# A change to a kernel

A Trainium2 kernel in raw Bass. Each change is traced through the code before it is run; then its result is given, and at the end why.

## The inputs

From the reference program:

~~~python
D_MODEL = 1024
BATCH = 1
SEQ = 1024
DEPTH = 2
DEC_BATCH = 8
DEC_SEQ = 4
PAST_LEN = 1024
PAGE_SIZE = 128
N_MIXERS = 2
N_SWA_LAYERS = (DEPTH + 1) // 2
N_MLA_LAYERS = DEPTH // 2
SWA_HEADS = 16
SWA_KV_HEADS = 4
SWA_GROUP = SWA_HEADS // SWA_KV_HEADS
SWA_HEAD_DIM = 64
WINDOW = 128
SWA_BLOCK = WINDOW
MLA_HEADS = 16
MLA_Q_LORA = 384
MLA_KV_LORA = 256
MLA_NOPE = 64
MLA_ROPE = 32
MLA_V = 64
MLA_Q_BLOCK = 128
ROPE_THETA = 10000.0
N_GROUPS = 8
EXPERTS_PER_GROUP = 8
N_EXPERTS = N_GROUPS * EXPERTS_PER_GROUP
TOP_K = 2
D_EXPERT = 256
MOE_BLOCK = 128
RMS_EPS = 1e-6
NEG_INF = -1e30
kernel_name = 'hybrid_swa_mla_hmoe_step'
~~~

The reference program's inputs, by name, type and shape:

~~~text
x_prompt: float32 [1, 1024, 1024]
x_sample: float32 [8, 4, 1024]
cache_swa_k: float32 [1, 8, 128, 4, 64]
cache_swa_v: float32 [1, 8, 128, 4, 64]
cache_mla_latent: float32 [1, 80, 128, 256]
cache_mla_krope: float32 [1, 80, 128, 32]
page_table: int32 [8, 8]
norm_attn: float32 [2, 1024]
norm_ffn: float32 [2, 1024]
norm_final: float32 [1024]
swa_w_qkv: float32 [1, 1024, 1536]
swa_b_qkv: float32 [1, 1536]
swa_sinks: float32 [1, 16]
swa_w_o: float32 [1, 1024, 1024]
swa_b_o: float32 [1, 1024]
mla_w_dqkv: float32 [1, 1024, 672]
mla_norm_q: float32 [1, 384]
mla_norm_kv: float32 [1, 256]
mla_w_uq: float32 [1, 384, 1536]
mla_w_uk: float32 [1, 256, 16, 64]
mla_w_uv: float32 [1, 256, 16, 64]
mla_w_o: float32 [1, 1024, 1024]
moe_w_group: float32 [2, 1024, 8]
moe_b_group: float32 [2, 8]
moe_w_expert: float32 [2, 1024, 64]
moe_b_expert: float32 [2, 64]
moe_w_gate: float32 [2, 64, 1024, 256]
moe_w_up: float32 [2, 64, 1024, 256]
moe_w_down: float32 [2, 64, 256, 1024]
~~~

## The kernel

This version passes the check below. Parts that the changes do not touch are left out, as marked.

~~~python
from contextlib import ExitStack
import numpy as np
import concourse.bass as bass
from concourse import mybir
F32 = mybir.dt.float32
I32 = mybir.dt.int32
ACT = mybir.ActivationFunctionType
ALU = mybir.AluOpType
AX = mybir.AxisListType
P = 128
D = 1024
SEQ = 1024
# ... lines 13 to 44 left out
EPS = 1e-6
# ... lines 46 to 103 left out
def wait_if(eng, sem, n):
    if not isinstance(n, int) or n > 0:
        eng.wait_ge(sem, n)
# ... lines 107 to 110 left out
    def __init__(self, eng, sem, per_tile=0):
        self.eng, self.sem, self.per_tile, self.base, self.n = eng, sem, per_tile, 0, 0
# ... lines 113 to 122 left out
class Phase:
# ... lines 124 to 130 left out
    def sb(self, name, shape, dt=F32):
        return self.stack.enter_context(self.nc.sbuf_tensor(self.tag + name, shape, dt))
    def ps(self, name, shape, dt=F32):
        return self.stack.enter_context(self.nc.psum_tensor(self.tag + name, shape, dt))
# ... lines 135 to 139 left out
def swa_attention_phase(nc, io, dram, cst, space, outer):
    ident = cst["ident"]
# ... lines 142 to 144 left out
    with ExitStack() as stack:
# ... lines 146 to 163 left out
        with ExitStack() as inner:
# ... lines 165 to 169 left out
            ss, ms, rms, rstd = (c.sb(n, [P, 2, 1]) for n in ("ss", "ms", "rms", "rstd"))
# ... lines 171 to 186 left out
            sq_done, ms_done, rms_done, h_done = (c.sem(n) for n in ("sq_done", "ms_done", "rms_done", "h_done"))
# ... lines 188 to 193 left out
            block = inner.enter_context(nc.Block(no_gpsimd_drain=True))
# ... lines 195 to 203 left out
            @block.sync
            def _(eng):
                xp = io["x_prompt"][0].rearrange("(t p) d -> t p d", p=P)
                eng.dma_start(x[:, 0, :], xp[0]).then_inc(x_in[0], 16)
                eng.dma_start(ident[:], io["c_ident"]).then_inc(ident_in, 16)
                wv = io["swa_w_qkv"][0].rearrange("(p c) n -> p c n", c=KC)
                for n in (2, 0, 1):
                    for k in range(0, KC, 2):
                        cols = slice(512 * n, 512 * n + 512)
                        eng.dma_start(w[:, k:k + 2, cols], wv[:, k:k + 2, cols]).then_inc(w_in[n], 16)
                    if n == 2:
                        eng.dma_start(x[:, 1, :], xp[1]).then_inc(x_in[1], 16)
                others = ("before", "iota", "causal", "rope", "valid", "aid", "rank")
                for n in others:
                    eng.dma_start(cst[n][:], io["c_" + n]).then_inc(const_in, 16)
                y = dram["expert_rows"].rearrange("(t k) d -> t k d", k=2)
                eng.wait_ge(zeroed, 1)
                for k in range(2):
                    eng.dma_start(y[SEQ + NS:ROWS, k], zeros[0:P - NS, :]).then_inc(stored, 16)
                eng.dma_start(dram["x0"][NS:P, :], zeros[0:P - NS, :]).then_inc(stored, 16)
                eng.dma_start(dram["x0"][0:NS, :], io["x_sample"].rearrange("b t d -> (b t) d")).then_inc(stored, 16)
                for t in range(2, TILES):
                    if t == 4:
                        eng.dma_start(kc[:], io["cache_swa_k"][0].rearrange("b w g d -> w b (g d)")).then_inc(cache_in, 16)
                        eng.dma_start(vc[:], io["cache_swa_v"][0].rearrange("b w g d -> w b (g d)")).then_inc(cache_in, 16)
                        eng.dma_start(sbias[:], io["c_swa_sample_bias"]).then_inc(cache_in, 16)
                        eng.dma_start(owner[:], io["c_swa_owner"]).then_inc(cache_in, 16)
                    eng.wait_ge(h_done, t - 1)
                    if t == PT:
                        eng.wait_ge(stored, 64)
                    eng.dma_start(x[:, t % 2, :], xp[t] if t < PT else dram["x0"][:]).then_inc(x_in[t % 2], 16)
                eng.wait_ge(klast_done, 1)
                eng.dma_start(io["o_swa_k_prompt"][0, 0].rearrange("w g d -> w (g d)"), klast[:, 0, :]).then_inc(kv_out, 16)
                eng.wait_ge(kv_done, 2 * PT)
                eng.dma_start(io["o_swa_v_prompt"][0, 0].rearrange("w g d -> w (g d)"), v[:, (PT - 1) % 3, :]).then_inc(kv_out, 16)
                eng.wait_ge(kv_out, 32)
                eng.wait_ge(const_in, 16 * len(others))
            @block.gpsimd
            def _(eng):
                eng.memset(cst["ones"][:], 1.0).then_inc(first_done, 1)
                eng.memset(kT[:, 2], 0.0).then_inc(first_done, 1)
                eng.memset(v[:, 2, :], 0.0).then_inc(first_done, 1)
                eng.memset(zeros[:], 0.0).then_inc(zeroed, 1)
            @block.scalar
            def _(eng):
# ... lines 249 to 254 left out
                def norm(t):
                    sl = t % 2
                    eng.wait_ge(x_in[sl], 16 * (t // 2) + 16)
                    wait_if(eng, sq_done, t)
                    eng.activation(junk[:], x[:, sl, :], ACT.Square, accum_out=ss[:, sl, :]).then_inc(sq_done, 1)
# ... lines 260 to 328 left out
            @block.vector
            def _(eng):
                ch = Chain(eng, chain)
                def norm(t):
                    sl = t % 2
                    eng.wait_ge(sq_done, t + 1)
                    eng.tensor_scalar(ms[:, sl, :], ss[:, sl, :], 1.0 / D, EPS, ALU.mult, ALU.add).then_inc(ms_done, 1)
                    eng.wait_ge(rms_done, t + 1)
                    ch.link(eng.reciprocal(rstd[:, sl, :], rms[:, sl, :]))
                    if t:
                        eng.wait_ge(t_made, rounds["h1", t - 1] + 1)
                    eng.scalar_tensor_tensor(out=h[:], in0=x[:, sl, :], scalar=rstd[:, sl, :],
# ... lines 341 to 428 left out
            @block.tensor
            def _(eng):
                def h_turn(t, half):
# ... lines 432 to 434 left out
                    for k in range(4):
                        ins = eng.transpose(ps_t[:, P * k:P * k + P], h[:, 4 * half + k::KC], ident[:])
                    ins.then_inc(t_made, 1)
                def q_turn(t, half):
# ... lines 439 to 441 left out
                    for k in range(4):
                        a = P * (4 * half + k)
                        ins = eng.transpose(ps_t[:, P * k:P * k + P], q[:, a:a + P], ident[:])
                    ins.then_inc(t_made, 1)
                def k_turn(t):
                    eng.wait_ge(kv_done, 2 * t + 2)
                    eng.wait_ge(t_done, rounds["k", t])
                    for g in range(KVH):
                        ins = eng.transpose(ps_t[:, P * g:P * g + P], kdup[:, g].rearrange("p a d -> p (a d)"), ident[:])
                    ins.then_inc(t_made, 1)
                def r_turn(t, half):
                    eng.wait_ge(rden_done, 2 * t + half + 1)
                    eng.wait_ge(t_done, rounds[f"r{half}", t])
                    for k in range(4):
                        ins = eng.transpose(ps_t[:, P * k:P * k + P], rdw[:, half, 2 * k:2 * k + 2].rearrange("p s d -> p (s d)"), ident[:])
# ... lines 457 to 496 left out
                def turn(m):
                    eng.wait_ge(p_done, 2 * m + 2)
                    wait_if(eng, pT_done, m)
                    for j in range(2):
                        for b in range(2):
                            ins = eng.transpose(ps_p[:, 2 * j + b, :], p[:, m % 2, j, WIN * b:WIN * b + WIN], ident[:])
# ... lines 503 to 532 left out
                for t in range(PT):
                    step = 0
                    for i in range(PAIRS):
# ... lines 536 to 541 left out
                        for _ in range(SHARE[i]):
# ... lines 543 to 564 left out
def swa_sample_attention(nc, io, dram, cst, oT_all, w_o, stack, q, klast, v, sink, cached, ps_t, ps_q, ps_s, ps_p, ps_o):
    ident = cst["ident"]
    NK = WIN + NT
    kc, vc, bias, owner, cache_in = cached
    with ExitStack() as inner:
# ... lines 570 to 586 left out
        block = inner.enter_context(nc.Block())
        @block.sync
        def _(eng):
            for b in range(NB):
                eng.dma_start(vn[:, b, :], v[NT * b:NT * b + NT, PT % 3, :]).then_inc(vn_in, 16)
            for n in range(2):
                for k in range(0, KC, 2):
                    cols = slice(512 * n, 512 * n + 512)
                    eng.dma_start(w_o[:, k:k + 2, cols], io["swa_w_o"][0].rearrange("(c p) n -> p c n", p=P)[:, k:k + 2, cols]).then_inc(wo_in, 16)
            for name, src, new in (("k", "cache_swa_k", klast[:, 1, :]), ("v", "cache_swa_v", v[:, PT % 3, :])):
                dst = io[f"o_swa_{name}_sample"][0].rearrange("b w g d -> b w (g d)")
                eng.dma_start(dst[:, 0:WIN - NT, :], io[src][0].rearrange("b w g d -> b w (g d)")[:, NT:, :]).then_inc(outs, 16)
                for b in range(NB):
                    eng.dma_start(dst[b, WIN - NT:, :], new[NT * b:NT * b + NT, :]).then_inc(outs, 16)
            eng.wait_ge(outs, 16 * 2 * (1 + NB))
            eng.wait_ge(wo_in, 16 * KC)
        @block.scalar
        def _(eng):
            for n in range(4):
                eng.wait_ge(kT_made, n + 1)
                eng.copy(kT[:, 2 * n:2 * n + 2, :, 0:WIN], banks[n].rearrange("p (b g w) -> p b g w", b=2, g=2)).then_inc(kT_done, 1)
            eng.wait_ge(nm_done, 1)
            for b in range(NB):
                eng.activation(s[:, b, :], s[:, b, :], ACT.Exp, bias=nm[:, b:b + 1], accum_out=den[:, b:b + 1]).then_inc(p_done, 1)
            eng.activation(es[:], es[:], ACT.Exp).then_inc(es_done, 1)
        @block.vector
        def _(eng):
# ... lines 614 to 658 left out
        @block.tensor
        def _(eng):
            for h in range(HEADS):
                ins = eng.transpose(flat[0:HD, NS * h:NS * h + NS], q[0:NS, HD * h:HD * h + HD], ident[0:NS, 0:NS])
            ins.then_inc(q_made, 1)
            for g in range(KVH):
                ins = eng.transpose(ps_p[0:HD, 0, NS * g:NS * g + NS], klast[0:NS, 1, HD * g:HD * g + HD], ident[0:NS, 0:NS])
            ins.then_inc(q_made, 1)
            eng.wait_ge(cache_in, 64)
            for n in range(4):
                for i in range(4):
                    ins = eng.transpose(banks[n][:, P * i:P * i + P], kc[:, 2 * n + i // 2, P * (i % 2):P * (i % 2) + P], ident[:])
                ins.then_inc(kT_made, 1)
            eng.wait_ge(q_done, KVH)
            eng.wait_ge(kn_done, KVH)
            for b in range(NB):
                if b % 3 == 0:
                    eng.wait_ge(kT_done, min(4, b // 2 + 2))
                a = (b % 3) * NK
                for g in range(KVH):
                    r = slice(HD * (g % 2), HD * (g % 2) + HD)
                    ins = eng.matmul(banks[b // 3][32 * g:32 * g + 32, a:a + NK], qs[r, b, g // 2, :], kT[r, b, g // 2, :], start=True, stop=True)
                if b in (2, 5, 7):
                    ins.then_inc(s_made, 1)
            for half in range(2):
                for i in range(4):
                    b = 4 * half + i
                    eng.wait_ge(p_done, b + 1)
                    eng.transpose((ps_t[:] if half else ps_p[:].rearrange("p a j -> p (a j)"))[:, P * i:P * i + P], s[:, b, 0:WIN], ident[:])
                    ins = eng.transpose((flat if half else ps_q[:])[0:NT, P * i:P * i + P], s[:, b, WIN:], ident[:])
                ins.then_inc(pT_made, 1)
            eng.wait_ge(vn_in, 16 * NB)
            for b in range(NB):
                if b % 4 == 0:
                    eng.wait_ge(pT_done, b // 2 + 2)
                out = banks[b // 2][:, KVW * (b % 2):KVW * (b % 2) + KVW]
                eng.matmul(out, pT[:, b, :], vc[:, b, :], start=True, stop=False)
                ins = eng.matmul(out, pnT[:, b, :], vn[:, b, :], start=False, stop=True)
            ins.then_inc(o_made, 1)
            eng.wait_ge(o_done, KVH)
            for n in range(4):
                ins = eng.transpose(ps_p[:, n, :], o[:, 2 * n:2 * n + 2, :].rearrange("p b d -> p (b d)"), ident[:])
            ins.then_inc(oT_made, 1)
def tail_phase(nc, io, dram, cst, layer, space, lg, gates):
    ident = cst["ident"]
# ... lines 704 to 711 left out
    with ExitStack() as stack:
        c = Phase(nc, stack, f"m{layer}_")
# ... lines 714 to 716 left out
        ss = c.sb("ss", [P, 2, 2])
        ms, rms, rstd = (c.sb(n, [P, 2, 1]) for n in ("ms", "rms", "rstd"))
# ... lines 719 to 750 left out
        run = c.sb("run", [P, 2, NE])
# ... lines 752 to 761 left out
        ps_v = c.ps("ps_v", [P, 512])
# ... lines 763 to 765 left out
        (yo_made, biased, x1_done, sq_done, ms_done, rms_done, ho_done, hoT_made, hoT_done, r_made, r_done, oh_done, cum_made,
         tbl_in, tbl_made, toks_done, rows_done, exp_in, exp_done, chain) = (c.sem(n) for n in (
             "yo_made", "biased", "x1_done", "sq_done", "ms_done", "rms_done", "ho_done", "hoT_made", "hoT_done", "r_made", "r_done",
# ... lines 769 to 786 left out
        block = stack.enter_context(nc.Block(no_gpsimd_drain=True))
# ... lines 788 to 796 left out
        @block.sync
        def _(eng):
# ... lines 799 to 844 left out
        @block.gpsimd
        def _(eng):
# ... lines 847 to 892 left out
        @block.scalar
        def _(eng):
# ... lines 895 to 905 left out
            for i, t in enumerate(ORDER):
# ... lines 907 to 909 left out
                for n in range(2):
                    a = slice(512 * n, 512 * n + 512)
                    eng.wait_ge(x1_done, 2 * i + n + 1)
                    if i:
                        eng.wait_ge(sq_done, 2 * i - 1 + n)
                    eng.activation(junk[:, a], x1[:, sl, a], ACT.Square, accum_out=ss[:, sl, n:n + 1]).then_inc(sq_done, 1)
# ... lines 916 to 970 left out
        @block.vector
        def _(eng):
# ... lines 973 to 983 left out
            def rows_in(i):
# ... lines 985 to 988 left out
                if i >= 2:
                    eng.wait_ge(x1_out[i % 2], 16 * (i // 2))
                    eng.wait_ge(sq_done, 2 * i - 2)
# ... lines 992 to 1006 left out
            def norm(i):
                sl = i % 2
                eng.wait_ge(sq_done, 2 * i + 1)
                link(eng.tensor_scalar(ms[:, sl, :], ss[:, sl, 0:1], 1.0 / D, EPS, ALU.mult, ALU.add))
                eng.wait_ge(sq_done, 2 * i + 2)
                eng.scalar_tensor_tensor(out=ms[:, sl, :], in0=ss[:, sl, 1:2], scalar=1.0 / D, in1=ms[:, sl, :],
                                         op0=ALU.mult, op1=ALU.add).then_inc(ms_done, 1)
                eng.wait_ge(rms_done, i + 1)
                link(eng.reciprocal(rstd[:, sl, :], rms[:, sl, :]))
# ... lines 1016 to 1020 left out
                eng.scalar_tensor_tensor(out=y[:, sl, :], in0=x1[:, sl, :], scalar=rstd[:, sl, :],
# ... lines 1022 to 1156 left out
            def behind(k):
# ... lines 1158 to 1181 left out
                if k == OV_FIRST + 2 * T:
                    eng.wait_ge(ov_made, 2 * T)
                    indices(EPAIRS, NCOL, ps_v[:, 0:OVPAIRS], over_done)
# ... lines 1185 to 1219 left out
        @block.tensor
        def _(eng):
# ... lines 1222 to 1235 left out
                    for j in range(4):
                        ins = eng.matmul(ps_y[NS * j:NS * j + NS, 0, 0:256], oT_all[:, k, SEQ:SEQ + NS], w_o[:, k, 256 * j:256 * j + 256],
                                         start=k == 0, stop=k == KC - 1)
                ins.then_inc(yo_made, 2)
            def ho_turn(i):
                eng.wait_ge(ho_done, i + 1)
                wait_if(eng, hoT_done, i)
                for k in range(KC):
                    ins = eng.transpose(ps_x[:, P * k:P * k + P], y[:, i % 2, k::KC], ident[:])
                ins.then_inc(hoT_made, 1)
            def route(i):
                eng.wait_ge(hoT_done, i + 1)
                wait_if(eng, r_done, i)
                for k in range(KC):
                    ins = eng.matmul(ps_r, xT[:, 0, k, :], wr[:, k, :], start=k == 0, stop=k == KC - 1)
                ins.then_inc(r_made, 1)
            def count(i):
                eng.wait_ge(oh_done, 2 * i + 1)
                wait_if(eng, tbl_in, 4 * i)
                eng.matmul(ps_c[:, 0:NE], cst["before"][:], ohs[:, i, :], start=True, stop=False)
                ins = eng.matmul(ps_c[:, 0:NE], cst["ones"][:], pre[:, i, :], start=False, stop=True)
                if i == T - 1:
                    eng.wait_ge(oh_done, 2 * T)
                    ins = eng.matmul(ps_c[:, NE:2 * NE], cst["ones"][:], pre[:, T, :], start=True, stop=True)
                ins.then_inc(cum_made, 1)
            def enter(i):
                eng.wait_ge(tbl_in, 4 * i + 4)
                for k in range(2):
                    ins = eng.matmul(ps_h[:, 0, 0:EPAIRS], slots[:, k, :], cols[:, k, :], start=i == 0 and k == 0, stop=i == T - 1 and k == 1)
                ins.then_inc(tbl_made, 1)
            for i, t in enumerate(ORDER):
                if t == PT:
                    project_sample(i)
                    ho_turn(i - 1)
                    route(i - 1)
                elif i == 0:
                    project(i, 0)
                    project(i, 1)
                    eng.wait_ge(wr_in, 32)
                else:
                    project(i, 0)
                    if i == 2:
                        count(0)
                    ho_turn(i - 1)
                    project(i, 1, range(2))
                    route(i - 1)
                    project(i, 1, range(2, KC))
                if i >= 2:
                    enter(i - 2)
                    count(i - 1)
            def keep_busy(n):
                for _ in range(n):
                    eng.transpose(ps_v[:, 0:P], ident[:], ident[:])
            keep_busy(14)
            ho_turn(T - 1)
            route(T - 1)
            enter(T - 2)
            keep_busy(22)
            count(T - 1)
            keep_busy(12)
            enter(T - 1)
            keep_busy(64)
            def turn(k):
                eng.wait_ge(xg_in[k % 3], 16 * (k // 3) + 16)
                if k:
                    eng.wait_ge(xT_done, k)
                for i in range(KC):
                    ins = eng.transpose(ps_x[:, P * i:P * i + P], xg[:, k % 3, i::KC], ident[:])
                ins.then_inc(xT_made, 1)
            def h_turn(k):
                eng.wait_ge(h_done, k + 1)
                if k:
                    eng.wait_ge(hT_done, k)
                for i in range(2):
                    ins = eng.transpose(ps_h[:, i, :], h[:, k % 2, i::2], ident[:])
                ins.then_inc(hT_made, 1)
            def gate_up(xT_now, gu_now, slot, i):
                for s in range(2):
                    r = slice(HALF * s, HALF * s + HALF)
                    ins = eng.matmul(gu_now[r], xT_now[:, i, r], w[:, slot, s, 0:2, DE * i:DE * i + DE], start=i == 0, stop=i == KC - 1)
                return ins
            def down(slot):
                for n in range(2):
                    for i in range(2):
                        for s in range(2):
                            r = slice(HALF * s, HALF * s + HALF)
                            ins = eng.matmul(ps_y[r, n, :], hT[:, i, r], w[:, slot, s, 2, D * i + 512 * n:D * i + 512 * n + 512],
                                             start=i == 0, stop=i == 1)
                return ins
            def down_pair(k):
                eng.wait_ge(hT_done, k + 1)
                eng.wait_ge(down_in[k % RING], 32 * (k // RING) + 32)
                if k:
                    eng.wait_ge(y0_done, k)
                    eng.wait_ge(y1_done, k)
                down(k % RING).then_inc(y_made, 1)
            def over_enter(n):
                eng.wait_ge(ov_in, 2 * n + 2)
                ins = eng.matmul(ps_v[:, 0:OVPAIRS], slots[:, 0, :], vcol[:], start=n == 0, stop=n == 2 * T - 1)
                ins.then_inc(ov_made, 1)
            def overflow(j):
                eng.wait_ge(v_x_in, 16 * j + 16)
                for i in range(KC):
                    ins = eng.transpose(ps_x[:, P * i:P * i + P], xo[:, i::KC], ident[:])
                ins.then_inc(v_xT_made, 1)
                eng.wait_ge(v_xT_done, j + 1)
                eng.wait_ge(v_w_in, 96 * j + 96)
                for i in range(KC):
                    ins = gate_up(xT[:, 0], ps_gu[:, 0], EPAIRS % RING, i)
                ins.then_inc(v_gu_made, 1)
                eng.wait_ge(v_h_done, j + 1)
                for i in range(2):
                    ins = eng.transpose(ps_h[:, i, :], h[:, 0, i::2], ident[:])
# ... lines 1349 to 1375 left out
def mla_projection_phase(nc, io, dram, cst, gates, cT, krT, c_sample, w_uv, first, first_at, qT_out):
    ident = cst["ident"]
# ... lines 1378 to 1381 left out
    with ExitStack() as stack:
# ... lines 1383 to 1391 left out
        ss, ms, rms, rstd = (c.sb(n, [P, 3]) for n in ("ss", "ms", "rms", "rstd"))
# ... lines 1393 to 1410 left out
        (x2_done, sq_done, ms_done, rms_done, h_done, hT_made, hT_done, a_made, a_done, sq2_done, ms2_done, rms2_done, c_done,
         cT_made, cT_done, q_made, q_done, qr_done, qT_made, qT_done, chain) = (c.sem(n) for n in (
             "x2_done", "sq_done", "ms_done", "rms_done", "h_done", "hT_made", "hT_done", "a_made", "a_done", "sq2_done", "ms2_done",
             "rms2_done", "c_done", "cT_made", "cT_done", "q_made", "q_done", "qr_done", "qT_made", "qT_done", "chain"))
# ... lines 1415 to 1421 left out
        block = stack.enter_context(nc.Block(no_gpsimd_drain=True))
        @block.sync
        def _(eng):
            ys = dram["expert_rows"].rearrange("(t p k) d -> t p k d", p=P, k=2)
            def load_expert_rows(i):
                r = count(i)
                eng.dma_start(yr[0:r, i % 2], ys[ORDER[i], 0:r]).then_inc(x_in[i % 2], 16)
            def load(i):
                eng.dma_start(x[:, i % 2, :], rows("x_ffn")[ORDER[i]]).then_inc(x_in[i % 2], 16)
                load_expert_rows(i)
            load_expert_rows(0)
            load_expert_rows(1)
            for k in range(0, KC, 4):
                eng.dma_start(w[:, k:k + 4, :], io["mla_w_dqkv"][0].rearrange("(p c) n -> p c n", c=KC)[:, k:k + 4, :]).then_inc(w_in, 16)
            for k in range(3):
                eng.dma_start(wq[:, k, :], io["mla_w_uq"][0].rearrange("(c p) n -> p c n", p=P)[:, k, :]).then_inc(wq_in, 16)
            eng.dma_start(w_uv[:], io["mla_w_uv"][0].rearrange("(c p) h d -> p c (h d)", p=P)).then_inc(wv_in, 16)
            for i in range(2, T):
                eng.wait_ge(h_done, i - 1)
                eng.wait_ge(x2_out[i % 2], 16 * (i // 2))
                load(i)
            eng.wait_ge(wv_in, 16)
        @block.gpsimd
        def _(eng):
            lat = io["o_mla_latent_prompt"][0, 0].rearrange("(t p) d -> t p d", p=P)
            rot = io["o_mla_krope_prompt"][0, 0].rearrange("(t p) d -> t p d", p=P)
            for i, t in enumerate(ORDER):
                sl = i % 2
                eng.wait_ge(c_done, i + 1)
                if t == PT:
                    eng.dma_start(io["o_mla_latent_sample"][0].rearrange("b t d -> (b t) d"), ckv[0:NS, sl, :]).then_inc(c_out[sl], 16)
                    eng.dma_start(io["o_mla_krope_sample"][0].rearrange("b t d -> (b t) d"), kr[0:NS, sl, :]).then_inc(c_out[sl], 16)
                else:
                    eng.dma_start(lat[t], ckv[:, sl, :]).then_inc(c_out[sl], 16)
                    eng.dma_start(rot[t], kr[:, sl, :]).then_inc(c_out[sl], 16)
            eng.wait_ge(c_out[0], 32 * 5)
            eng.wait_ge(c_out[1], 32 * 4)
        @block.scalar
        def _(eng):
            eng.activation(table_row[:], cst["ones"][:, 0:1], ACT.Sqrt)
            qh = dram["q_heads"].rearrange("h d (t p) -> t d h p", p=P)
            def norm(i):
# ... lines 1464 to 1467 left out
                eng.activation(junk[:], x[:, sl, :], ACT.Square, accum_out=ss[:, 0:1]).then_inc(sq_done, 1)
# ... lines 1469 to 1483 left out
            def squares(i):
                r = count(i)
                eng.wait_ge(a_done, a_total(i))
                eng.wait_ge(sq_done, min(i + 2, T))
                eng.activation(junk[0:r, 0:QL], a[0:r, 0:QL], ACT.Square, accum_out=ss[0:r, 1:2]).then_inc(sq2_done, 1)
                eng.wait_ge(sq2_done, 2 * i + 1)
                eng.activation(junk[0:r, 0:KVL], a[0:r, QL:QL + KVL], ACT.Square, accum_out=ss[0:r, 2:3]).then_inc(sq2_done, 1)
                eng.wait_ge(ms2_done, i + 1)
                eng.activation(rms[0:r, 1:3], ms[0:r, 1:3], ACT.Sqrt).then_inc(rms2_done, 1)
            def latents_out(i):
# ... lines 1494 to 1496 left out
                eng.copy(cqT[:, :, 0:r], ps_c[:, 0:QL].rearrange("p (c j) -> p c j", c=3)[:, :, 0:r]).then_inc(cT_done, 1)
                eng.copy(krT[NOPE:QD, place(i)], ps_c[0:ROPE, QL:QL + r]).then_inc(cT_done, 1)
                for k in range(2):
                    eng.copy(cT[:, k, place(i)], ps_a[:, 1, KB + P * k:KB + P * k + r]).then_inc(cT_done, 1)
# ... lines 1501 to 1544 left out
        @block.vector
        def _(eng):
            ch = Chain(eng, chain)
            def norm(i):
# ... lines 1549 to 1554 left out
                eng.wait_ge(sq_done, i + 1)
                eng.tensor_scalar(ms[:, 0:1], ss[:, 0:1], 1.0 / D, EPS, ALU.mult, ALU.add).then_inc(ms_done, 1)
                eng.wait_ge(rms_done, i + 1)
                ch.link(eng.reciprocal(rstd[:, 0:1], rms[:, 0:1]))
                wait_if(eng, hT_made, i)
                eng.scalar_tensor_tensor(out=h[:], in0=x[:, sl, :], scalar=rstd[:, 0:1],
# ... lines 1561 to 1565 left out
                for n, (part, f) in enumerate(((lo, cos), (hi, sin), (hi, cos), (lo, sin))):
                    eng.tensor_tensor(t4[0:r, n, 0:heads, :], part, f, ALU.mult).then_inc(chain, 1)
                    ch.n += 1
                eng.wait_ge(chain, ch.base + ch.n)
                ch.link(eng.tensor_tensor(dst[:, :, 0:16], t4[0:r, 0, 0:heads, :], t4[0:r, 1, 0:heads, :], ALU.subtract))
                ch.link(eng.tensor_tensor(dst[:, :, 16:32], t4[0:r, 2, 0:heads, :], t4[0:r, 3, 0:heads, :], ALU.add))
                eng.sem_inc(out_sem, 1)
            def rotate_q(i):
                eng.wait_ge(q_done, q_total(i))
                v = q[0:count(i), :, NOPE:QD]
                rotate(i, v, v, HEADS, qr_done)
            def latents(i):
                r, sl = count(i), i % 2
                eng.wait_ge(sq2_done, 2 * i + 2)
                ch.link(eng.tensor_scalar(ms[0:r, 1:2], ss[0:r, 1:2], 1.0 / QL, EPS, ALU.mult, ALU.add))
                eng.tensor_scalar(ms[0:r, 2:3], ss[0:r, 2:3], 1.0 / KVL, EPS, ALU.mult, ALU.add).then_inc(ms2_done, 1)
                eng.wait_ge(rms2_done, i + 1)
                ch.link(eng.reciprocal(rstd[0:r, 1:3], rms[0:r, 1:3]))
                if i >= 2:
                    eng.wait_ge(c_out[sl], 32 * (i // 2))
                wait_if(eng, cT_made, i)
                eng.scalar_tensor_tensor(out=cq[0:r], in0=a[0:r, 0:QL], scalar=rstd[0:r, 1:2], in1=gain_q[0:r], op0=ALU.mult,
                                         op1=ALU.mult).then_inc(chain, 1)
                eng.scalar_tensor_tensor(out=ckv[0:r, sl, :], in0=a[0:r, QL:QL + KVL], scalar=rstd[0:r, 2:3], in1=gain_kv[0:r],
                                         op0=ALU.mult, op1=ALU.mult).then_inc(chain, 1)
                ch.n += 2
                rotate(i, a[0:r, QL + KVL:].unsqueeze(1), kr[0:r, sl, :].unsqueeze(1), 1, c_done)
                if ORDER[i] == PT:
                    ch.link(eng.tensor_copy(c_sample[:], ckv[0:NS, sl, :]))
            norm(0)
            for i in range(T):
                if i >= 2:
                    rotate_q(i - 2)
                if i + 1 < T:
                    norm(i + 1)
                latents(i)
            rotate_q(T - 2)
            rotate_q(T - 1)
        @block.tensor
        def _(eng):
            def h_turn(i):
                eng.wait_ge(h_done, i + 1)
                wait_if(eng, qT_done, 2 * i - 4)
                for k in range(KC):
                    ins = eng.transpose(ps_t[:, P * k:P * k + P], h[:, k::KC], ident[:])
                ins.then_inc(hT_made, 1)
            def latents(i, n):
                width = KB if n else 512
                eng.wait_ge(hT_done, i + 1)
                wait_if(eng, a_done, a_total(i - 1) if i else 0)
                wait_if(eng, cT_done, 4 * i)
                for k in range(KC):
                    ins = eng.matmul(ps_a[:, n, 0:width], hT[:, k, :], w[:, k, 512 * n:512 * n + width], start=k == 0, stop=k == KC - 1)
                if n:
                    ins.then_inc(a_made, 1)
            def latents_sample(i):
                eng.wait_ge(hT_done, i + 1)
                eng.wait_ge(w_in, 32)
                for k in range(KC):
                    for j in range(4):
                        ins = eng.matmul(ps_a[NS * j:NS * j + NS, 0, 0:CA], hT[:, k, 0:NS], w[:, k, CA * j:CA * j + CA],
                                         start=k == 0, stop=k == KC - 1)
                ins.then_inc(a_made, 1)
            def queries(i, ns):
                eng.wait_ge(cT_done, 4 * i + 4)
                if i:
                    eng.wait_ge(q_done, q_total(i - 1))
                for n in ns:
                    for k in range(3):
                        ins = eng.matmul(ps_q[:, n, :], cqT[:, k, :], wq[:, k, 512 * n:512 * n + 512], start=k == 0, stop=k == 2)
                    if n == 2:
                        ins.then_inc(q_made, 1)
            def queries_sample(i):
                eng.wait_ge(cT_done, 4 * i + 4)
                for k in range(3):
                    for j in range(4):
                        ins = eng.matmul(ps_q[NS * j:NS * j + NS, 0, 0:CB], cqT[:, k, 0:NS], wq[:, k, CB * j:CB * j + CB],
                                         start=k == 0, stop=k == 2)
                ins.then_inc(q_made, 1)
            def c_turn(i):
                r, sl = count(i), i % 2
                eng.wait_ge(c_done, i + 1)
                eng.wait_ge(a_done, a_total(i))
                wait_if(eng, cT_done, 4 * i)
                for k in range(3):
                    eng.transpose(ps_c[:, P * k:P * k + r], cq[0:r, P * k:P * k + P], ident[0:r, 0:r])
                eng.transpose(ps_c[0:ROPE, QL:QL + r], kr[0:r, sl, :], ident[0:r, 0:r])
                for k in range(2):
                    ins = eng.transpose(ps_a[:, 1, KB + P * k:KB + P * k + r], ckv[0:r, sl, P * k:P * k + P], ident[0:r, 0:r])
                ins.then_inc(cT_made, 1)
            def q_turn(i, half):
                r = count(i)
                eng.wait_ge(qr_done, i + 1)
                eng.wait_ge(hT_done, min(i + 3, T))
                wait_if(eng, qT_done, 2 * i + half)
                for hh in range(8):
                    ins = eng.transpose(ps_t[0:QD, P * hh:P * hh + r], q[0:r, 8 * half + hh, :], ident[0:r, 0:r])
                ins.then_inc(qT_made, 1)
            h_turn(0)
            for i in range(T):
                if ORDER[i] == PT:
# ... lines 1667 to 1691 left out
def mla_prompt_phase(nc, io, dram, cst, cT, krT, oT_all, w_uv, wk, ahead, qT_out):
# ... lines 1693 to 1698 left out
    ident = cst["ident"]
# ... lines 1700 to 1716 left out
    with ExitStack() as stack:
# ... lines 1718 to 1738 left out
        block = stack.enter_context(nc.Block())
        @block.sync
        def _(eng):
            eng.dma_start(wk[:], io["mla_w_uk"][0].rearrange("(c p) h d -> p c (h d)", p=P)).then_inc(wk_in, 16)
            for b in range(2):
                for s in range(2):
                    eng.dma_start(kT[NOPE:QD, b, s, :], krT[NOPE:QD, 0:SEQ]).then_inc(rot_in, 16)
            eng.wait_ge(qT_out, 16 * TILES)
            for cc in range(PAIRS):
                if cc >= 2:
                    eng.wait_ge(s_made, NU * (cc - 1))
                eng.dma_start(qT[:, cc % 2], dram["q_heads"][2 * cc:2 * cc + 2, :, 0:SEQ].rearrange("h d s -> d h s")).then_inc(q_in[cc % 2], 16)
                if cc == 1:
                    qh = dram["q_heads"]
                    for s in range(2):
                        eng.dma_start(ahead["qn"][NOPE * s:NOPE * s + NOPE], qh[s::2, 0:NOPE, SEQ:SEQ + NS].rearrange("h d r -> d h r")).then_inc(ahead_in, 16)
                        eng.dma_start(ahead["qr"][NOPE * s:NOPE * s + ROPE], qh[:, NOPE:QD, SEQ:SEQ + NS].rearrange("h d r -> d h r")).then_inc(ahead_in, 16)
                    eng.dma_start(ahead["mask"][:], io["c_sample_mask"]).then_inc(ahead_in, 16)
                    eng.dma_start(ahead["table"][:], io["page_table"].rearrange("b (x n) -> x (b n)", x=1)).then_inc(ahead_in, 16)
            eng.wait_ge(ahead_in, 16 * 6)
        @block.scalar
        def _(eng):
# ... lines 1761 to 1804 left out
        @block.vector
        def _(eng):
# ... lines 1807 to 1853 left out
        @block.tensor
        def _(eng):
# ... lines 1856 to 1881 left out
            def turn(m):
# ... lines 1883 to 1885 left out
                for t in range(n + 1):
# ... lines 1887 to 1889 left out
                    ins = eng.transpose(ps_p[:, P * t:P * t + P], p[:, m % 2, P * t:P * t + P], ident[:])
                ins.then_inc(pT_made, 1)
            def recips_turn(r):
                eng.wait_ge(rden_done, r + 1)
                for i in range(4):
                    ins = eng.transpose(ps_p[:, P * i:P * i + P], rdw[:, r % 2, i].rearrange("p s d -> p (s d)"), ident[:])
# ... lines 1896 to 1952 left out
def mla_sample_phase(nc, io, dram, cst, cT, krT, c_sample, oT_all, w_uv, w_uk, ahead, w_o):
# ... lines 1954 to 1956 left out
    ident = cst["ident"]
# ... lines 1958 to 1962 left out
    with ExitStack() as stack:
# ... lines 1964 to 1993 left out
        block = stack.enter_context(nc.Block(no_gpsimd_drain=True))
# ... lines 1995 to 2010 left out
        @block.sync
        def _(eng):
            load_pages(eng, 0, even_in)
        @block.gpsimd
        def _(eng):
            load_pages(eng, 1, odd_in)
        @block.scalar
        def _(eng):
            for b in range(2):
                for n in (6, 7):
                    load_page(eng, b, n, third_in)
            def latents_out(i, groups):
                for g in groups:
                    j, k = g // 6, (g - 6 if g >= 6 else g)
                    eng.wait_ge(t_made, TURNED * i + g + 1)
                    eng.copy(cpT[:, j, :, 256 * k:256 * k + 256], ps_a[:, g % 2, :].rearrange("p (c j) -> p c j", c=2)).then_inc(tA_done, 1)
            eng.wait_ge(wT_made, 2)
            eng.copy(w_ukT[:, 4:8].rearrange("p h c j -> p (h c j)"), ps_p[:]).then_inc(wT1_done, 1)
            latents_out(0, (0, 1, 2, 3, 6, 7, 8, 9))
            for i in range(BP):
                if i + 1 < BP:
                    latents_out(i + 1, (0, 1, 2, 3))
                if i == 1:
                    for k in range(0, KC, 2):
                        eng.dma_start(w_o[:, k:k + 2, :], io["mla_w_o"][0].rearrange("(c p) n -> p c n", p=P)[:, k:k + 2, :]).then_inc(w_o_in, 16)
                eng.wait_ge(sn_done, i + 1)
                if i:
                    eng.wait_ge(pT_made, 2 * i)
                    eng.wait_ge(den_done, i)
                eng.activation(p[:, 0:SEQ], ps_s[:], ACT.Exp, bias=nm[:, 2:3], accum_out=den[:, 0:1]).then_inc(p_done, 1)
                eng.activation(p[:, SEQ:], sn[:], ACT.Exp, bias=nm[:, 2:3], accum_out=den[:, 1:2]).then_inc(p_done, 1)
                eng.wait_ge(pT_made, 2 * i + 1)
                wait_if(eng, o_made, i)
                eng.copy(pT[:, 0:4, :].rearrange("p a r -> p (a r)"), ps_p[:, 0:512]).then_inc(pA_done, 1)
                if i + 1 < BP:
                    latents_out(i + 1, (6, 7, 8, 9))
            eng.wait_ge(w_o_in, 16 * 4)
        @block.vector
        def _(eng):
# ... lines 2050 to 2092 left out
        @block.tensor
        def _(eng):
            for half, bank in enumerate((ps_a[:].rearrange("p a b -> p (a b)"), ps_p)):
                for i in range(4):
                    for k in range(2):
                        cc = 4 * half + i
                        ins = eng.transpose(bank[:, (2 * i + k) * P:(2 * i + k + 1) * P], w_uk[:, k, P * cc:P * cc + P], ident[:])
# ... lines 2100 to 2116 left out
            def turn(i, groups):
                for g in groups:
# ... lines 2119 to 2126 left out
                    if g in BY_DVE:
                        for n in range(4):
                            ins = eng.transpose(ps_a[0:QD, g % 2, P * n:P * n + P], rp[:, i % 3, 4 * (g - 4) + n, :], ident[:])
                    else:
                        j, k = g // 6, (g - 6 if g >= 6 else g)
                        for half in range(2):
                            for n in range(2):
                                ins = eng.transpose(ps_a[:, g % 2, 256 * half + P * n:256 * half + P * n + P],
                                                    places[(2 * i + j) % 6][:, 2 * k + n, P * half:P * half + P], ident[:])
# ... lines 2136 to 2138 left out
            for i in range(BP):
# ... lines 2140 to 2162 left out
                for n in range(PAGES):
                    ins = eng.transpose(ps_p[:, P * n:P * n + P], p[:, P * n:P * n + P], ident[:])
                    if n == 3:
                        ins.then_inc(pT_made, 1)
                ins = eng.transpose(ps_n[0:NS, P:2 * P], p[:, SEQ:], ident[:])
# ... lines 2168 to 2172 left out
                wait_if(eng, o_done, i)
                for n in range(PAGES):
                    for j in range(2):
                        eng.matmul(ps_o[R * j:R * j + R, 0:KVL], pT[:, n, R * j:R * j + R], places[(2 * i + j) % 6][:, n, :], start=n == 0, stop=False)
                for j in range(2):
                    ins = eng.matmul(ps_o[R * j:R * j + R, 0:KVL], pnT[:, R * j:R * j + R], c_sample[:], start=False, stop=True)
                ins.then_inc(o_made, 1)
                if i + 1 < BP:
                    turn(i + 1, (8, 9))
                eng.wait_ge(o_done, i + 1)
                for k in range(2):
                    ins = eng.transpose(ps_n[:, 256 + P * k:256 + P * k + P], ol[:, P * k:P * k + P], ident[:])
                ins.then_inc(oT_made, 1)
            eng.wait_ge(oT_done, 2 * BP)
            for cc in range(HEADS // 2):
                for k in range(2):
                    for s in range(2):
                        hh = 2 * cc + s
                        ins = eng.matmul(ps_p[HD * s:HD * s + HD, NS * cc:NS * cc + NS], w_uv[:, k, HD * hh:HD * hh + HD],
                                         olT[:, k, hh].rearrange("p b t -> p (b t)"), start=k == 0, stop=k == 1)
            ins.then_inc(y_made, 1)
def final_phase(nc, io, dram, cst, gates, space):
    ident = cst["ident"]
    T = TILES
    count = lambda t: NS if t == PT else P
    with ExitStack() as stack:
        c = Phase(nc, stack, "f_")
        x, gain = space["x_last"], space["gain_last"]
        yr = space["ring"][:].rearrange("p a s n f -> p (a s n f)")[:, 6 * KC * DE:6 * KC * DE + 2 * T * D].rearrange("p (t k d) -> p t k d", t=T, k=2)
        weights = c.sb("weights", [P, T, 2, P])
        junk = c.sb("junk", [P, 2, D])
        ss, ms, rms, rstd = (c.sb(n, [P, T]) for n in ("ss", "ms", "rms", "rstd"))
        ps = c.ps("ps", [P, 4, D])
        chain, y_in, stored = c.sem("chain"), c.sems("y_in", T), c.sem("stored")
        w_done, made, x3_done, sq_done, ms_done, rms_done, y_done = (c.sem(n) for n in (
            "w_done", "made", "x3_done", "sq_done", "ms_done", "rms_done", "y_done"))
        block = stack.enter_context(nc.Block())
        ys = dram["expert_rows"].rearrange("(t p k) d -> t p k d", p=P, k=2)
        prompt = io["o_y_prompt"][0].rearrange("(t p) d -> t p d", p=P)
        @block.sync
        def _(eng):
            for t in range(T):
                r = count(t)
                eng.dma_start(yr[0:r, t], ys[t, 0:r]).then_inc(y_in[t], 16)
            for t in range(T):
                r = count(t)
                eng.wait_ge(y_done, t + 1)
                dst = io["o_y_sample"].rearrange("b t d -> (b t) d") if t == PT else prompt[t]
                eng.dma_start(dst, x[0:r, t, :]).then_inc(stored, 16)
            eng.wait_ge(stored, 16 * T)
        @block.scalar
        def _(eng):
            for t in range(T):
                r = count(t)
                eng.wait_ge(x3_done, t + 1)
                wait_if(eng, sq_done, t - 1)
                eng.activation(junk[0:r, t % 2], x[0:r, t, :], ACT.Square, accum_out=ss[0:r, t:t + 1]).then_inc(sq_done, 1)
                eng.wait_ge(ms_done, t + 1)
                eng.activation(rms[0:r, t:t + 1], ms[0:r, t:t + 1], ACT.Sqrt).then_inc(rms_done, 1)
        @block.vector
        def _(eng):
            ch = Chain(eng, chain)
            for t in range(T):
                for k in range(2):
                    eng.tensor_scalar(weights[:, t, k, :], ident[:], gates[:, k, t:t + 1], None, ALU.mult).then_inc(w_done, 1)
            def add(t):
                r = count(t)
                eng.wait_ge(made, t + 1)
                eng.tensor_tensor(x[0:r, t, :], ps[0:r, t % 4, :], x[0:r, t, :], ALU.add).then_inc(x3_done, 1)
            add(0)
            for t in range(T):
                r = count(t)
                if t + 1 < T:
                    add(t + 1)
                eng.wait_ge(sq_done, t + 1)
                eng.tensor_scalar(ms[0:r, t:t + 1], ss[0:r, t:t + 1], 1.0 / D, EPS, ALU.mult, ALU.add).then_inc(ms_done, 1)
                eng.wait_ge(rms_done, t + 1)
                ch.link(eng.reciprocal(rstd[0:r, t:t + 1], rms[0:r, t:t + 1]))
                eng.scalar_tensor_tensor(out=x[0:r, t, :], in0=x[0:r, t, :], scalar=rstd[0:r, t:t + 1], in1=gain[0:r],
                                         op0=ALU.mult, op1=ALU.mult).then_inc(y_done, 1)
        @block.tensor
        def _(eng):
            for t in range(T):
                r = count(t)
                eng.wait_ge(w_done, 2 * t + 2)
                eng.wait_ge(y_in[t], 16)
                wait_if(eng, x3_done, t - 3)
                for n in range(2):
                    for k in range(2):
                        ins = eng.matmul(ps[0:r, t % 4, 512 * n:512 * n + 512], weights[0:r, t, k, 0:r], yr[0:r, t, k, 512 * n:512 * n + 512],
                                         start=k == 0, stop=k == 1)
                ins.then_inc(made, 1)
OUTPUTS = [
    ("o_y_prompt", (1, SEQ, D)), ("o_y_sample", (NB, NT, D)),
    ("o_swa_k_prompt", (1, 1, WIN, KVH, HD)), ("o_swa_v_prompt", (1, 1, WIN, KVH, HD)),
    ("o_swa_k_sample", (1, NB, WIN, KVH, HD)), ("o_swa_v_sample", (1, NB, WIN, KVH, HD)),
    ("o_mla_latent_prompt", (1, 1, SEQ, KVL)), ("o_mla_krope_prompt", (1, 1, SEQ, ROPE)),
    ("o_mla_latent_sample", (1, NB, NT, KVL)), ("o_mla_krope_sample", (1, NB, NT, ROPE)),
]
def reserve_rows(nc, outer, layer):
# ... lines 2273 to 2287 left out
def reserve_ring(nc, outer, space, layer):
    outer.enter_context(nc.sbuf_tensor(f"first{layer}", [P, 2 * 3 * KC * DE], F32, side="right"))
# ... lines 2290 to 2296 left out
def build(nc, io):
# ... lines 2298 to 2306 left out
    with ExitStack() as stack:
        c = Phase(nc, stack, "")
        cst = {
            "ident": c.sb("ident", [P, P]), "before": c.sb("before", [P, P]), "iota": c.sb("iota", [P, P]),
# ... lines 2311 to 2344 left out
def kernel(**inputs):
# ... lines 2346 to 2357 left out
    return tuple(r.results[0][name] for name, _ in OUTPUTS)
~~~

## The check

Each version is built for the chip and then run in the instruction-level simulator with its race detector on. The run must end, and the outputs must be finite and agree with the reference within bounds. A version can fail by a data race, a semaphore race, a deadlock, NaN or inf, wrong values, a read of memory that it has not written, or a refusal by the build. The simulator fills memory that was never written with NaN and refuses most reads of bytes that still belong to an earlier tile.

## Change 1, to the kernel above

~~~diff
--- before.py
+++ after.py
@@ -2220,6 +2220,10 @@
                 dst = io["o_y_sample"].rearrange("b t d -> (b t) d") if t == PT else prompt[t]
                 eng.dma_start(dst, x[0:r, t, :]).then_inc(stored, 16)
             eng.wait_ge(stored, 16 * T)
+        @block.gpsimd
+        def _(eng):
+            eng.wait_ge(sq_done, 1)
+            eng.tensor_scalar(rstd[:, 0:1], ss[:, 0:1], EPS, -0.5, ALU.add, ALU.pow)
         @block.scalar
         def _(eng):
             for t in range(T):
~~~

### Trace

1. The diff has one hunk, in `final_phase`. A new `@block.gpsimd` body is added between the sync and scalar bodies. It waits `sq_done >= 1`, then issues one `tensor_scalar` that reads `ss[:, 0:1]` and writes `rstd[:, 0:1]` with add `EPS`, then pow -0.5. The shapes are [128, 1] fp32, both in SBUF. No increment is attached. No PSUM bank, DMA or existing line changes.

2. Are the operands legal? `ss, ms, rms, rstd` come from `c.sb(n, [P, T])`, so all four are SBUF tensors. The Trainium skill's PSUM page bars GpSimd from PSUM only, and `ps` is not touched. Both columns start at a multiple of 4 bytes. Whether pow is accepted on this engine the Trainium skill does not say; the printed lines give no sign of a refusal.

3. Is `ss[:, 0:1]` written before the new read? For t = 0, r = count(0) = 128. The scalar body issues `eng.activation(junk[0:r, t % 2], x[0:r, t, :], ACT.Square, accum_out=ss[0:r, t:t + 1]).then_inc(sq_done, 1)`. That writes all 128 partitions of column 0 and moves `sq_done` from 0 to 1. The new `eng.wait_ge(sq_done, 1)` orders the read behind it. For t = 1 the square writes column 1, for t = 8 column 8 on 32 rows, so nothing rewrites column 0. The read of `ss` closes.

4. Does the extra waiter disturb `sq_done`? Increments come only from the scalar body, one per t, nine in all. Value 1 can be met first only by the t = 0 square. The vector body waits on the same semaphore at t + 1, and a wait consumes nothing. Nothing in the block clears it. No different increment can stand in, so the semaphore use is sound.

5. Can it hang? The gpsimd wait needs the t = 0 square, which needs `x3_done >= 1`, from `add(0)`, which needs `made >= 1`. None of these depends on gpsimd. The chain is as before, and the new body ends.

6. Who else writes `rstd[:, 0:1]`? The vector body at t = 0 does: `add(1)`, then `eng.wait_ge(sq_done, t + 1)` with value 1, then `ms`, then `ms_done` = 1. The scalar Sqrt gives `rms_done` = 1. Vector then waits `rms_done >= 1` and runs `ch.link(eng.reciprocal(rstd[0:r, t:t + 1], rms[0:r, t:t + 1]))`, that is, `rstd[0:128, 0:1]`. These are exactly the bytes that gpsimd writes.

7. Is there an edge between the two writes? From gpsimd to vector: the new instruction increments nothing, so vector, scalar and sync cannot wait for it. From vector to gpsimd: gpsimd waits only for `sq_done` 1, which happens before `ms`, Sqrt and the reciprocal. Both writes therefore follow the same event and are otherwise free. The architecture page of the Trainium skill states that each engine has its own instruction stream and that they synchronise only through semaphores. The write-write pair is unordered.

8. Is the reader also exposed? The vector `scalar_tensor_tensor` takes `scalar=rstd[0:r, t:t + 1]`; at t = 0 it reads column 0. It is ordered behind the reciprocal through `ch.link`, but not behind or ahead of the gpsimd write. That is a second unordered pair, write against read. At t = 1 and at t = 8 the columns are 1 and 8, so only the first trip is involved.

9. What about values? Vector's own value is 1/sqrt(ss/1024 + EPS). The gpsimd value is (ss + EPS)^-0.5, without the 1/1024, hence about 32 times smaller. If it landed between reciprocal and multiply, tile 0 of `o_y_prompt` would be finite but wrong. The likely timing has it landing before the reciprocal, since vector must pass `ms`, a Sqrt on scalar and two semaphore hops; it would then be overwritten harmlessly. NaN does not arise, because `ss` is a sum of squares and `EPS` is positive.

10. Weighing: the missing order holds on every schedule, since no semaphore links gpsimd to vector after `sq_done` = 1, and the race detector is on. Wrong values would need an unlikely landing. A refusal over pow has no supporting line. The forecast is a data race on `rstd[:, 0:1]` between the gpsimd `tensor_scalar` and vector's reciprocal or its following read.

Verdict before the run: it fails with a data race (chance of passing: 3 in 100).

### Result

The version was refused by the build.

~~~text
AssertionError: tensor_scalar on nc.gpsimd: op0=add and op1=pow must each be one of bypass, add, subtract, mult, max, min, is_equal, is_gt, is_ge, is_le, is_lt, the Pool engine's TENSOR_SCALAR op set (neuron-cc: NCC_IXCG966 "Instruction engine check failed (Pool)"; a bit-vector op pair is a Vector-engine-only form there, NCC_IBIR766). not_equal and the bit-vector ops run on nc.vector.tensor_scalar; divide, pow, mod and abs_max on neither engine's tensor_scalar
  line 2360, in kernel: build(nc, io)
  line 2342, in build: final_phase(nc, io, dram, cst, gates, space)
  line 2223, in final_phase: @block.gpsimd
  line 2226, in _: eng.tensor_scalar(rstd[:, 0:1], ss[:, 0:1], EPS, -0.5, ALU.add, ALU.pow)
~~~

## Trying a fix

The message refuses `op1=pow` in the added Pool `tensor_scalar`: its op set holds `add` but not `pow`, and `pow` is on neither engine's `tensor_scalar`. Step 2 missed this. Replacing the op alone would expose the unordered writes of `rstd[:, 0:1]` from steps 6 to 8 and the missing 1/1024 of step 9. The repair tried here takes allowed ops, a result that is used, and an increment. Pool can take the linear part of tile 0's norm: `ss` times `1.0 / D` plus `EPS` into `ms[:, 0:1]`, counted on `ms_done`. Vector must then skip that write at t = 0. The existing scalar Sqrt and Vector reciprocal supply the power -0.5, since the Pool op set has no root. No other printed line uses `ALU.pow`.

~~~diff
--- before.py
+++ after.py
@@ -2224,5 +2224,5 @@
         def _(eng):
             eng.wait_ge(sq_done, 1)
-            eng.tensor_scalar(rstd[:, 0:1], ss[:, 0:1], EPS, -0.5, ALU.add, ALU.pow)
+            eng.tensor_scalar(ms[:, 0:1], ss[:, 0:1], 1.0 / D, EPS, ALU.mult, ALU.add).then_inc(ms_done, 1)
         @block.scalar
         def _(eng):
@@ -2250,5 +2250,6 @@
                     add(t + 1)
                 eng.wait_ge(sq_done, t + 1)
-                eng.tensor_scalar(ms[0:r, t:t + 1], ss[0:r, t:t + 1], 1.0 / D, EPS, ALU.mult, ALU.add).then_inc(ms_done, 1)
+                if t:
+                    eng.tensor_scalar(ms[0:r, t:t + 1], ss[0:r, t:t + 1], 1.0 / D, EPS, ALU.mult, ALU.add).then_inc(ms_done, 1)
                 eng.wait_ge(rms_done, t + 1)
                 ch.link(eng.reciprocal(rstd[0:r, t:t + 1], rms[0:r, t:t + 1]))
~~~

Mult and add are in the listed op set. Pool alone writes `ms[:, 0:1]` and raises `ms_done` to 1; scalar waits for that before Sqrt. Vector's first increment, at t = 1, follows `rms_done` 1 and hence Pool's, so the total stays nine and no count is ambiguous. `rstd` again has one writer. The new risk is two engines incrementing `ms_done`, but the order above closes it. A pass is likely. Chance of passing: 93 in 100.

The patched version passed the check.

The run confirms that the patched version builds, ends without a race and gives values within bounds; it was not run on a chip. The patch cures the fault: Pool now computes tile 0's mean square plus `EPS` with ops that are in its set, and `ms_done` orders its use. It gives up the one-instruction root and Pool's write of `rstd[:, 0:1]`; scalar and vector still finish that column.

## Why change 1 failed

The builder checks both ops of a Pool `tensor_scalar` against that engine's fixed op set while `build` traces `final_phase`, so the kernel never reaches the simulator or its race detector. The rule comes from the message. Moving the line to `nc.vector` would not have made it legal. Before the change no Pool `tensor_scalar` stood in this block: vector scaled with `ALU.mult` and `ALU.add`, and scalar took the root with `ACT.Sqrt`.

On a chip. The build refuses this version, so no program exists and nothing reaches a chip.

The trace in hindsight. Step 2 went wrong. It tested the memory space and the start alignment, then passed over the operation with "the printed lines give no sign of a refusal." The absence of a rule in view was taken as acceptance. Step 10 repeated it, so its forecast of a data race named the wrong kind of failure. What the print did show is that every printed `tensor_scalar` of the kernel before the change uses `ALU.mult`, alone or with `ALU.add`, and that the root is formed with `ACT.Sqrt` followed by `reciprocal`. That was a warning, though not the rule itself.

Steps 6 to 8 describe two real unordered pairs on `rstd[:, 0:1]`, but no run shows them, since the build comes first. The patched version has neither, because Pool writes `ms[:, 0:1]` instead and `ms_done` orders that write before the Sqrt.

To carry over. When a change adds a `tensor_scalar` on `nc.gpsimd`, check each ALU op against the Pool op set before looking at ordering: `ALU.pow` is refused there, and by the message on `nc.vector.tensor_scalar` too.
